# Two-layer hybrid attention and recurrence network forward pass with split-precision matmuls

A Trainium2 kernel in Tile, and a series of changes to it. Each change is traced through the code, then its result is given.

The kernel keeps the residual stream in `x_t` and runs mixers, feed-forward parts and hybrid attention blocks over 256 tokens. Weights stream from `wpk` as 1024-column sub-blocks, which `new_sub` splits into a high part `h` and a low part `l`; `projT` and `projV` accumulate three products of weight and activation parts in PSUM tiles of tag `pp`. ScalarE and VectorE evacuate those tiles, apply norms, gates and softmax, and split the results again for the next projection. Large activations rotate through 13 slots of tag `a8`, two-column temporaries through 8 slots of tag `w2`. Semaphores follow from the traced reads and writes, and a slot passes to the next tile of its tag only when every access to the earlier one is done.

## The inputs

The reference program's inputs, by name, type and shape:

~~~text
x: float32 [1, 256, 2048]
positions: int32 [1, 256]
mix_pre_g: float32 [2, 2048]
mix_post_g: float32 [2, 2048]
ffn_pre_g: float32 [2, 2048]
ffn_post_g: float32 [2, 2048]
ffn_up: float32 [2, 2048, 8192]
ffn_conv_w: float32 [2, 3, 8192]
ffn_conv_b: float32 [2, 8192]
ffn_down: float32 [2, 4096, 2048]
ab_w_in: float32 [1, 2048, 5200]
pool_w: float32 [1, 4, 256, 256]
pool_b: float32 [1, 4, 256]
pool_scale: float32 [1, 1024]
ab_w_out: float32 [1, 2048, 2048]
cd_w_in: float32 [1, 2048, 2880]
q_norm_g: float32 [1, 512]
w_q_up: float32 [1, 512, 1536]
kv_norm_g: float32 [1, 256]
w_kv_up: float32 [1, 256, 2048]
lru_conv_w: float32 [1, 4, 1024]
lru_conv_b: float32 [1, 1024]
lru_wa: float32 [1, 8, 128, 128]
lru_ba: float32 [1, 1024]
lru_wx: float32 [1, 8, 128, 128]
lru_bx: float32 [1, 1024]
lru_lambda: float32 [1, 1024]
cd_w_out: float32 [1, 2048, 2048]
norm_g_2: float32 [2, 2048]
w_in_2: float32 [2, 2048, 7700]
fox_fb_2: float32 [2, 4]
diff_lam_2: float32 [2, 4, 64]
diff_norm_g_2: float32 [2, 128]
gla_wa2_2: float32 [2, 16, 256]
gla_ba_2: float32 [2, 256]
gla_norm_g_2: float32 [2, 128]
w_out_2: float32 [2, 2048, 2048]
final_norm_g_2: float32 [2048]
~~~

## The kernel

This version passes the check below. Parts that the changes do not touch are left out, as marked.

~~~python
import math
from contextlib import ExitStack
import numpy as np
import concourse.bass as bass
import concourse.tile as tile
from concourse import mybir
from concourse._compat import with_exitstack
F32 = mybir.dt.float32
F32R = mybir.dt.float32r
I32 = mybir.dt.int32
U8 = mybir.dt.uint8
AF = mybir.ActivationFunctionType
OP = mybir.AluOpType
P = 128
T = 256
DM = 2048
KT = DM // P
DFF = 4096
NEG = -3.0e38
TAKEN = -3.3e38
OFF = -1.0e30
EPS = 1e-6
MAGIC = float(0x5F3759DF)
N_SUB = 899
EVAC = 200
ATT = -60
SEG = {}
_o = 0
for _n, _w in (("fox_q", 512), ("fox_k", 512), ("fox_v", 512), ("fox_f", 4), ("fox_g", 512),
               ("diff_q", 512), ("diff_k", 512), ("diff_v", 512), ("diff_g", 512),
               ("moba_q", 512), ("moba_k", 512), ("moba_v", 512), ("moba_g", 512),
               ("gla_q", 256), ("gla_k", 256), ("gla_v", 512), ("gla_a", 16), ("gla_g", 512)):
    SEG[_n] = _o
    _o += _w
PRM = {}
_o = 0
for _n, _w in ([(f"{g}{l}", 16) for g in ("mix_pre", "mix_post", "ffn_pre", "ffn_post", "norm2_") for l in (0, 1)]
               + [("final", 16)]
               + [(f"fcw{l}", 192) for l in (0, 1)] + [(f"fcb{l}", 64) for l in (0, 1)]
               + [("pool_b", 8), ("pool_s", 8), ("qng", 4), ("kvg", 2), ("lcw", 32), ("lcb", 8),
                  ("lba", 8), ("lbx", 8), ("llam", 8)]
               + [(f"{g}{l}", w) for l in (0, 1) for g, w in (("gba", 2), ("dng", 1), ("gng", 1), ("ffb", 1))]):
    PRM[_n] = (_o, _w)
    _o += _w
NPRM = _o
CST = {}
# ... lines 47 to 50 left out
NCST = _o
# ... lines 52 to 58 left out
def kernel_body(
# ... lines 60 to 63 left out
    pos: bass.AP,
    prm: bass.AP,
    cst: bass.AP,
    cst2: bass.AP,
# ... lines 68 to 72 left out
):
    nc = tc.nc
    PS = bass.MemoryType.PSUM
    cp = ctx.enter_context(tc.tile_pool(name="cp", bufs=1))
    ap_ = ctx.enter_context(tc.tile_pool(name="actp", bufs=13))
    rawp = ctx.enter_context(tc.tile_pool(name="rawp", bufs=5))
    hlp = ctx.enter_context(tc.tile_pool(name="hlp", bufs=4))
    wk = ctx.enter_context(tc.tile_pool(name="wk", bufs=8))
    sm = ctx.enter_context(tc.tile_pool(name="sm", bufs=6))
    pp = ctx.enter_context(tc.tile_pool(name="pp", bufs=4, space=PS))
    pa = ctx.enter_context(tc.tile_pool(name="pa", bufs=4, space=PS))
    V, S, G, TE = nc.vector, nc.scalar, nc.gpsimd, nc.tensor
    def a8(dt=F32, shape=None):
        return ap_.tile(shape or [P, 8, T], dt, tag="a8", name="a8")
    def w2(dt=F32, shape=None):
        return wk.tile(shape or [P, 2, T], dt, tag="w2", name="w2")
    def small(n, tag="s8", dt=F32):
        return sm.tile([P, n], dt, tag=tag, name=tag)
    prm_t = cp.tile([P, NPRM], F32, name="prm_t")
    cst_t = cp.tile([P, NCST], F32, name="cst_t")
    x_t = cp.tile([P, KT, T], F32, name="x_t")
    def pc(name, i=0, n=1):
        o, w = PRM[name]
        return prm_t[:, o + i : o + i + n]
    def cc(name):
        o, w = CST[name]
        return cst_t[:, o : o + w]
    raw0 = [rawp.tile([P, 1024], F32, tag="raw", name="raw") for _ in range(5)]
    with tc.high_priority(offset=3000):
        nc.sync.dma_start(x_t[:, 0:1], xT[:, 0:1])
        nc.sync.dma_start(prm_t[:, 0:32], prm[:, 0:32])
        nc.sync.dma_start(raw0[0][:, 0:256], wpk[0][:, 0:256])
        nc.sync.dma_start(raw0[0][:, 256:], wpk[0][:, 256:])
        nc.sync.dma_start(x_t[:, 1:3], xT[:, 1:3])
        nc.sync.dma_start(raw0[1], wpk[1])
        nc.sync.dma_start(raw0[2], wpk[2])
        nc.sync.dma_start(x_t[:, 3:8], xT[:, 3:8])
        nc.sync.dma_start(raw0[3], wpk[3])
        nc.sync.dma_start(raw0[4], wpk[4])
        nc.sync.dma_start(x_t[:, 8:16], xT[:, 8:16])
    nc.sync.dma_start(cst_t, cst)
    nc.sync.dma_start(prm_t[:, 32:], prm[:, 32:])
    ident = cc("ident")
    ones = cc("ones")
    ws = {"u": 8, "n": 0}
    def new_sub():
        with tc.high_priority(offset=3000):
            n = ws["n"]
            if n < len(raw0):
                r = raw0[n]
            else:
                r = rawp.tile([P, 1024], F32, tag="raw", name="raw")
                nc.sync.dma_start(r, wpk[n])
            h = hlp.tile([P, 1024], F32R, tag="h", name="h")
            l = hlp.tile([P, 1024], F32R, tag="l", name="l")
            for a in (slice(0, 256), slice(256, 1024)) if n == 0 else (slice(0, 1024),):
                S.activation(out=h[:, a], in_=r[:, a], func=AF.Copy)
                V.tensor_tensor(out=l[:, a], in0=r[:, a], in1=h[:, a].bitcast(F32), op=OP.subtract)
            ws["h"], ws["l"], ws["u"] = h, l, 0
            ws["n"] = n + 1
    def blk(key, units=1):
        if ws["u"] == 8:
            new_sub()
        u = ws["u"]
        assert u + units <= 8
        plan.append((ws["n"] - 1, u, key))
        ws["u"] = u + units
        return ws["h"][:, u * P : (u + units) * P], ws["l"][:, u * P : (u + units) * P]
    def projT(ks, cols, key, xs, evac, hooks={}, hold=False):
        nb = (len(cols) + 1) // 2
        pts = [pp.tile([P, 2, T], F32, tag="pp", name="pp") for _ in range(nb)]
        for i, k in enumerate(ks):
            if i in hooks:
                hooks[i]()
            xh, xl = xs(k)
            last = i == len(ks) - 1
            cs = []
            for ci, c in enumerate(cols):
                h, l = blk(key(k, c))
                o = pts[ci // 2][:, ci % 2]
                TE.matmul(o, h, xh, start=(i == 0 and ci % 2 == 0), stop=False, skip_group_check=True)
                TE.matmul(o, l, xh, start=False, stop=False, skip_group_check=True)
                cs.append((o, h))
                if len(cols) <= 2:
                    TE.matmul(o, h, xl, start=False, stop=last, skip_group_check=True)
            if len(cols) > 2:
                for o, h in cs:
                    TE.matmul(o, h, xl, start=False, stop=last, skip_group_check=True)
        def evacs():
            with tc.high_priority(offset=EVAC):
                for b in range(nb):
                    evac(b, pts[b])
        if hold:
            return evacs
        evacs()
    def projV(ks, key, xs, evac):
        pts = [pp.tile([P, 512], F32, tag="pp", name="pp") for _ in range(2)]
        for i, k in enumerate(ks):
            xh, xl = xs(k)
            h, l = blk(key(k), 4)
            last = i == len(ks) - 1
            for q in range(2):
                sl = slice(q * P, q * P + P)
                TE.matmul(pts[q], xh[:, sl], h, start=(i == 0), stop=False, skip_group_check=True)
                TE.matmul(pts[q], xh[:, sl], l, start=False, stop=False, skip_group_check=True)
                TE.matmul(pts[q], xl[:, sl], h, start=False, stop=last, skip_group_check=True)
        with tc.high_priority(offset=EVAC):
            for q in range(2):
                evac(q, pts[q])
    def split(val, hi, lo):
        S.activation(out=hi, in_=val, func=AF.Copy)
        V.tensor_tensor(out=lo, in0=val, in1=hi.bitcast(F32), op=OP.subtract)
    eps_t = cp.tile([P, 1], F32, name="eps_t")
    V.memset(eps_t, 4.0 * EPS)
    def rsqrt(ss, n, width):
        y = small(n, "ny")
        V.tensor_scalar(out=y, in0=ss, scalar1=4.0 / width, scalar2=4.0 * EPS, op0=OP.mult, op1=OP.add)
        p = small(n, "nr")
        S.activation(out=p, in_=ss, func=AF.Sqrt, scale=4.0 / width, bias=eps_t)
        iy = small(n, "ny")
        V.reciprocal(out=iy, in_=y)
# ... lines 194 to 197 left out
        r = sm.tile([P, n], F32, tag="rc", name="rc")
        V.tensor_tensor(out=r, in0=a, in1=b, op=OP.add)
        return r
    def sqrt_ready(after):
        S.activation(out=small(1, "nr"), in_=after, func=AF.Sqrt, scale=0.0, bias=eps_t)
    def col_sums(sqs, ps=None, last=True):
        first = ps is None
        if first:
            ps = pa.tile([P, 2], F32, tag="pa", name="pn")
        for i, a in enumerate(sqs):
            for q in range(2):
                TE.matmul(ps[:, q : q + 1], a[:, q * P : q * P + P], ones[:, 0:1], start=(first and q == 0 and i == 0),
                          stop=(last and i == len(sqs) - 1), skip_group_check=True)
        return ps
    def rstd_sums(sqs, n):
        return rsqrt(col_sums(sqs), 2, n)
    def rstd_rows(r):
        pb = pa.tile([P, T], F32, tag="pa", name="pn")
        for q in range(2):
            dg = sm.tile([P, P], F32, tag="dg", name="dg", bufs=2)
            V.tensor_scalar(out=dg, in0=ident, scalar1=r[:, q : q + 1], scalar2=None, op0=OP.mult)
            TE.matmul(pb[:, q * P : q * P + P], ones, dg, start=(q == 0), stop=True, skip_group_check=True)
        return pb
    def to_sb(pb):
        rb = sm.tile([P, 2, T], F32, tag="rb", name="rb", bufs=3)
        S.activation(out=rb[:, 0], in_=pb, func=AF.Copy)
        S.activation(out=rb[:, 1], in_=pb, func=AF.Copy)
        return rb
    def rstd_sb(sqs, n):
        r = rstd_sums(sqs, n)
        return r, to_sb(rstd_rows(r))
    class XS:
        def __init__(self, gname):
            self.g = gname
            self.h = [a8(F32R) for _ in range(2)]
            self.l = [a8(F32R) for _ in range(2)]
            self.acc = w2()
        def add(self, k, n=2):
            for j in range(k, k + n):
                hi, lo = self.h[j // 8][:, j % 8], self.l[j // 8][:, j % 8]
                S.activation(out=hi, in_=x_t[:, j], func=AF.Copy, scale=pc(self.g, j))
                V.scalar_tensor_tensor(out=lo, in0=x_t[:, j], scalar=pc(self.g, j), in1=hi.bitcast(F32),
                                       op0=OP.mult, op1=OP.subtract)
        def squares(self):
            for k in range(0, KT, 2):
                sq = w2() if k else self.acc
                S.activation(out=sq, in_=x_t[:, k : k + 2], func=AF.Square)
                if k:
                    V.tensor_tensor(out=self.acc, in0=self.acc, in1=sq, op=OP.add)
        def hooks(self, held):
            def sums():
                self.rc = rstd_sums([self.acc[:, 0], self.acc[:, 1]], DM)
            def rows():
                self.rb = to_sb(rstd_rows(self.rc))
            return {3: sums, 9: rows, 11: held}
        def __call__(self, k):
            return self.h[k // 8][:, k % 8], self.l[k // 8][:, k % 8]
    class Post:
        def __init__(self, gname):
            self.g = gname
            self.m = None
        def evac(self, c, ps):
            last, n = c == KT - 1, 1 if c >= KT - 2 else 2
            if c == 0:
                self.m = [a8() for _ in range(2)]
                self.acc = w2()
            with tc.high_priority(offset=20000 if last else 0):
                sq = w2() if c else self.acc
                S.activation(out=sq[:, 0:n], in_=ps[:, 0:n], func=AF.Square)
                if last:
                    self.sq = sq[:, 0]
                elif c:
                    V.tensor_tensor(out=self.acc[:, 0:n], in0=self.acc[:, 0:n], in1=sq[:, 0:n], op=OP.add)
            for j in range(n):
                V.tensor_scalar(out=self.m[(c + j) // 8][:, (c + j) % 8], in0=ps[:, j],
                                scalar1=pc(self.g, c + j), scalar2=None, op0=OP.mult)
        def mid(self):
            self.ps = col_sums([self.acc[:, 0], self.acc[:, 1]], last=False)
        def finish(self, nxt):
            with tc.high_priority(offset=20000):
                pb = rstd_rows(rsqrt(col_sums([self.sq], self.ps), 2, DM))
            rb = sm.tile([P, T], F32, tag="rb1", name="rb1", bufs=1)
            for k in range(0, KT, 2):
                with tc.high_priority(offset=20000 if k < 4 else 3000 - 24 * k):
                    t = w2()
                    w = 1 if k < 4 else 2
                    for j in range(k, k + 2, w):
                        e = slice(j % 8, j % 8 + w)
                        V.tensor_tensor(out=t[:, j - k : j - k + w], in0=self.m[j // 8][:, e],
                                        in1=(pb if k < 4 else rb).unsqueeze(1).to_broadcast([P, w, T]), op=OP.mult)
                        V.tensor_tensor(out=x_t[:, j : j + w], in0=x_t[:, j : j + w], in1=t[:, j - k : j - k + w], op=OP.add)
                    nxt.add(k)
                    if k == 0:
                        S.activation(out=rb, in_=pb, func=AF.Copy)
            nxt.squares()
    def out_proj(key, korder, xs, evac, wide=6, mid=None):
        if wide:
            projT(korder, list(range(wide)), key, xs, lambda b, ps: evac(2 * b, ps))
        for c in list(range(wide, 14, 2)) + [14, 15]:
            projT(korder, [c, c + 1] if c < 14 else [c], key, xs, lambda b, ps, c=c: evac(c, ps),
                  {len(korder) // 2: mid} if mid and c == 15 else {})
    QS = (slice(0, P), slice(P, 3 * P))
# ... lines 300 to 315 left out
    def pipeline(n, first, second, depth=2):
        held = []
        for i in range(n):
            held.append(first(i))
            if i >= depth:
                second(i - depth, held[i - depth])
        for i in range(max(n - depth, 0), n):
            second(i, held[i])
    def p_trans(p, dst):
        ps = pa.tile([P, 3 * P], F32, tag="pa", name="pa")
        for i in range(3):
            TE.transpose(ps[:, i * P : i * P + P], p[:, i * P : i * P + P], ident)
        V.tensor_copy(dst, ps)
    def av_T(pt, v0, v1, o, start):
        TE.matmul(o, v0, pt[:, 0 : 2 * P], start=start, stop=False, skip_group_check=True)
        TE.matmul(o[:, P : 2 * P], v1, pt[:, 2 * P : 3 * P], start=False, stop=True, skip_group_check=True)
    def ev_mul(dst, xsn):
        def f(b, ps):
            V.tensor_tensor(out=dst[:, 2 * b : 2 * b + 2], in0=ps, in1=xsn.rb, op=OP.mult)
        return f
    def mixer0(xs, post):
        W = lambda k, c: ("ab_w_in", 0, k * P, ((c, P),))
        KS = range(KT)
# ... lines 339 to 346 left out
        wiT = sm.tile([P, 2, 16], F32, tag="wi", name="wi", bufs=1)
        def ev_misc(b, ps):
            V.tensor_tensor(out=kid[0:64, 0], in0=ps[0:64, 0], in1=xs.rb[0:64, 0], op=OP.mult)
            V.tensor_tensor(out=misc[:, 0], in0=ps[:, 0], in1=xs.rb[:, 0], op=OP.mult)
            nc.sync.dma_start(kid[64:128, 0], kid[0:64, 0])
            pt = pa.tile([P, 2, P], F32, tag="pa", name="pa")
            for q in range(2):
                TE.transpose(pt[:, q], misc[:, 0, q * P : q * P + P], ident)
            V.tensor_scalar(out=wiT, in0=pt[:, :, 64:80], scalar1=1.0 / 32.0, scalar2=None, op0=OP.mult)
# ... lines 356 to 358 left out
        def index_scores(q):
            nk = P * (q + 1)
            acc = sc[:, QS[q]]
            for g in range(4):
                pts = [pa.tile([P, 2, T], F32, tag="pa", name="pa") for _ in range(2)]
# ... lines 364 to 394 left out
        def scores(h):
            ps = pa.tile([P, 3 * P], F32, tag="pa", name="pa")
            TE.matmul(ps[:, QS[0]], qT[:, h, 0:P], kT[:, h, 0:P], start=True, stop=True, skip_group_check=True)
            TE.matmul(ps[:, QS[1]], qT[:, h, P:T], kT[:, h, :], start=False, stop=True, skip_group_check=True)
            return smax(ps, mb, 128.0 ** -0.5)[0]
# ... lines 400 to 430 left out
            def ev_pool(b, ps, g=g):
                t = w2()
                for j in range(2):
                    V.tensor_scalar(out=t[:, j], in0=ps[:, j], scalar1=pc("pool_b", 2 * g + j),
                                    scalar2=pc("pool_s", 2 * g + j), op0=OP.add, op1=OP.mult)
                split(t, mh[1][:, 2 * g : 2 * g + 2], ml[1][:, 2 * g : 2 * g + 2])
            projT(range(2), [0, 1], lambda k, c, g=g: ("pool_w", 0, g * 256 + k * P, ((c * P, P),)),
                  lambda k, g=g: (ph[:, 2 * g + k], pl[:, 2 * g + k]), ev_pool)
        for h in range(0, 8, 2):
            o = pa.tile([P, 2, T], F32, tag="pa", name="pa")
# ... lines 441 to 474 left out
    def mixer1(xs, post):
        KS = range(KT)
# ... lines 477 to 482 left out
        def rec_input(j, hooks={}):
            projT(KS, [832 + P * j, 832 + P * j + P], lambda k, c: ("cd_w_in", 0, k * P, ((c, P),)), xs,
                  lambda b, ps: ev_mul(xr, xs)(j // 2, ps), hooks)
        def rec_conv(j):
            for n in (j, j + 1):
                S.activation(out=xc[:, n], in_=xr[:, n], func=AF.Identity, scale=pc("lcw", 24 + n), bias=pc("lcb", n))
                for d in (1, 2, 3):
                    V.scalar_tensor_tensor(out=xc[:, n, d:], in0=xr[:, n, : T - d], scalar=pc("lcw", 8 * (3 - d) + n),
                                           in1=xc[:, n, d:], op0=OP.mult, op1=OP.add)
            split(xc[:, j : j + 2], xch[:, j : j + 2], xcl[:, j : j + 2])
# ... lines 493 to 500 left out
        for i in range(6):
            g = pc("qng", i) if i < 4 else pc("kvg", i - 4)
            S.activation(out=ch[:, i], in_=z[:, i], func=AF.Copy, scale=g)
            V.scalar_tensor_tensor(out=cl[:, i], in0=z[:, i], scalar=g, in1=ch[:, i].bitcast(F32),
# ... lines 505 to 509 left out
        pi_ = w2(I32, [P, T])
        nc.sync.dma_start(pi_, pos.to_broadcast([P, T]))
        ang, rt = w2(), w2()
        tab = w2()
# ... lines 514 to 517 left out
        BIG = 12582912.0
# ... lines 519 to 528 left out
                V.tensor_scalar(out=a, in0=a, scalar1=math.pi / 2, scalar2=None, op0=OP.add)
            V.tensor_scalar(out=a, in0=a, scalar1=3.1415925, scalar2=-3.1415925, op0=OP.min, op1=OP.max)
            S.activation(out=a, in_=a, func=AF.Sin)
        V.tensor_scalar(out=tab[:, 1], in0=tab[:, 1], scalar1=cc("sgn"), scalar2=None, op0=OP.mult)
        rec_input(6)
        rec_conv(4)
        kr = w2()
        projT(KS, [6], kz, xs, lambda b, ps: V.tensor_tensor(out=kr[:, 0], in0=ps[:, 0], in1=xs.rb[:, 0], op=OP.mult))
        rec_conv(6)
        gr, gi = a8(), a8()
        def rec_gate(n):
            def ev_g(b, ps):
                S.activation(out=gr[:, n], in_=ps[:, 0], func=AF.Sigmoid, bias=pc("lba", n))
                S.activation(out=gi[:, n], in_=ps[:, 1], func=AF.Sigmoid, bias=pc("lbx", n))
            projT([n], ["lru_wa", "lru_wx"], lambda k, c: (c, 0, k * P, ((0, P),)),
                  lambda k: (xch[:, k], xcl[:, k]), ev_g)
        for n in range(6):
            rec_gate(n)
        xq = lambda k: (ch[:, k], cl[:, k])
        xk = lambda k: (ch[:, 4 + k], cl[:, 4 + k])
        qn, kn = a8(), a8()
        qrs = a8()
        qr, qsw = qrs[:, 0:4], qrs[:, 4:8]
        kq = lambda k, c: ("w_q_up", 0, k * P, c)
        for h in range(0, 8, 2):
            projT(range(4), [((h * 192, P),), ((h * 192 + 192, P),)], kq, xq,
                  lambda b, ps, h=h: V.tensor_tensor(out=qn[:, h : h + 2], in0=ps, in1=rqb, op=OP.mult))
        rec_gate(6)
        rec_gate(7)
        for i in range(0, 4, 2):
            projT(range(4), [((384 * j + 128, 64), (384 * j + 320, 64)) for j in (i, i + 1)], kq, xq,
                  lambda b, ps, i=i: V.tensor_tensor(out=qr[:, i : i + 2], in0=ps, in1=rqb, op=OP.mult))
        nc.sync.dma_start(kr[64:128, 0], kr[0:64, 0])
        for a, b in ((0, 32), (32, 0), (64, 96), (96, 64)):
            nc.sync.dma_start(kr[a : a + 32, 1], kr[b % 64 : b % 64 + 32, 0])
            nc.sync.dma_start(qsw[a : a + 32], qr[b : b + 32])
        for v, w, n in ((kr[:, 0:1], kr[:, 1:2], 1), (qr, qsw, 4)):
            V.tensor_tensor(out=v, in0=v, in1=tab[:, 0:1].to_broadcast([P, n, T]), op=OP.mult)
            V.tensor_tensor(out=w, in0=w, in1=tab[:, 1:2].to_broadcast([P, n, T]), op=OP.mult)
            V.tensor_tensor(out=v, in0=v, in1=w, op=OP.add)
        kk = lambda k, c: ("w_kv_up", 0, k * P, c)
        for h in range(0, 8, 2):
            projT(range(2), [((h * 256, P),), ((h * 256 + 256, P),)], kk, xk,
                  lambda b, ps, h=h: V.tensor_tensor(out=kn[:, h : h + 2], in0=ps, in1=rkb, op=OP.mult))
        vt = a8(shape=[P, 2, 1024])
        for n in range(2):
            projV(range(2), lambda k, n=n: ("w_kv_up", 0, k * P, tuple((h * 256 + P, P) for h in range(4 * n, 4 * n + 4))),
                  xk, lambda q, ps, n=n: S.activation(out=vt[:, q, 512 * n : 512 * n + 512], in_=ps, func=AF.Copy,
                                                      scale=rkc[:, q : q + 1]))
        lam = pc("llam", 0, 8)
        sp = sm.tile([P, 4, 8], F32, tag="sp", name="sp", bufs=1)
        V.scalar_tensor_tensor(out=sp[:, 0], in0=lam, scalar=-1.0, in1=lam, op0=OP.mult, op1=OP.max)
# ... lines 581 to 585 left out
        V.memset(sp[:, 2], 2.0 / 17.0)
        for n in (15, 13, 11, 9, 7, 5, 3, 1):
            V.tensor_tensor(out=sp[:, 2], in0=sp[:, 2], in1=sp[:, 1], op=OP.mult)
            V.tensor_scalar(out=sp[:, 2], in0=sp[:, 2], scalar1=2.0 / n, scalar2=None, op0=OP.add)
        V.tensor_tensor(out=sp[:, 2], in0=sp[:, 2], in1=sp[:, 0], op=OP.mult)
        V.tensor_scalar(out=sp[:, 3], in0=lam, scalar1=-1.0, scalar2=0.0, op0=OP.mult, op1=OP.max)
        V.tensor_tensor(out=sp[:, 3], in0=sp[:, 3], in1=sp[:, 2], op=OP.add)
        V.tensor_scalar(out=sp[:, 2], in0=sp[:, 3], scalar1=8.0, scalar2=None, op0=OP.mult)
        V.tensor_scalar(out=sp[:, 3], in0=sp[:, 3], scalar1=-8.0, scalar2=None, op0=OP.mult)
        mh, ml = [a8(F32R), None], [a8(F32R), None]
        ob = {}
        def scores(hh):
            r = slice(64 * (hh % 2), 64 * (hh % 2) + 64)
            ps = pa.tile([P, 3 * P], F32, tag="pa", name="pa")
            for q in range(2):
                sl, nk = slice(q * P, q * P + P), P * (q + 1)
                TE.matmul(ps[:, QS[q]], qn[:, hh, sl], kn[:, hh, 0:nk], start=(q == 0), stop=False,
                          skip_group_check=True)
                TE.matmul(ps[:, QS[q]], qr[r, hh // 2, sl], kr[r, 0, 0:nk], start=False, stop=True,
                          skip_group_check=True)
            return smax(ps, cc("chunk"), 192.0 ** -0.5)[0]
        def values(hh, p):
            pt = w2(shape=[P, 3 * P])
            p_trans(p, pt)
            if hh % 2 == 0:
                ob[0] = pa.tile([P, 2, T], F32, tag="pa", name="pa")
            av_T(pt, vt[:, 0, hh * P : hh * P + P], vt[:, 1, hh * P : hh * P + P], ob[0][:, hh % 2], hh % 2 == 0)
            if hh % 2:
                split(ob[0], mh[0][:, hh - 1 : hh + 1], ml[0][:, hh - 1 : hh + 1])
        pipeline(8, scores, values)
        gy = a8()
        def y_gate(j):
            def ev_y(b, ps):
                t = w2()
                V.tensor_tensor(out=t, in0=ps, in1=xs.rb, op=OP.mult)
                S.activation(out=gy[:, j : j + 2], in_=t, func=AF.Gelu_apprx_tanh)
            projT(KS, [1856 + P * j, 1856 + P * j + P], lambda k, c: ("cd_w_in", 0, k * P, ((c, P),)), xs, ev_y)
        y_gate(0)
        y_gate(2)
        mh[1], ml[1] = a8(F32R), a8(F32R)
        for n in range(0, 8, 2):
            V.tensor_tensor(out=gi[:, n : n + 2], in0=gi[:, n : n + 2], in1=xc[:, n : n + 2], op=OP.mult)
        for n in range(8):
            S.activation(out=xc[:, n], in_=gr[:, n], func=AF.Tanh, scale=sp[:, 2, n : n + 1])
        for n in range(8):
            S.activation(out=gr[:, n], in_=gr[:, n], func=AF.Exp, scale=sp[:, 3, n : n + 1])
        for n in range(0, 8, 2):
            t = w2()
# ... lines 634 to 654 left out
    def hybrid(l, xs, consts, nxt, mid=None):
        cA, cE = consts
        KS = range(KT)
        WI = "w_in_2"
        def c2(name):
            o, w = C2[name]
            return cA[:, o : o + w]
# ... lines 662 to 670 left out
        def ev0(b, ps):
            if b == 0:
                for j in range(2):
                    V.scalar_tensor_tensor(out=gq[:, j], in0=ps[:, j], scalar=0.125, in1=xs.rb[:, j],
                                           op0=OP.mult, op1=OP.mult)
            elif b == 1:
                V.tensor_tensor(out=gk, in0=ps, in1=xs.rb, op=OP.mult)
            else:
                V.tensor_tensor(out=misc[:, 0], in0=ps[:, 0], in1=xs.rb[:, 0], op=OP.mult)
        held = projT(KS, list(range(5)), lambda k, c: (WI, l, k * P, G0[c]), xs, ev0, hold=True)
        qkt = [a8()]
        def qk_proj(nm, o, hooks={}):
            qk = qkt[-1]
            c = SEG[nm] + P * (o % 4)
            projT(KS, [c, c + P], key, xs, lambda b, ps: ev_mul(qk, xs)(o // 2, ps), hooks)
# ... lines 686 to 689 left out
        pz = pa.tile([P, 2, T], F32, tag="pa", name="pa")
# ... lines 691 to 702 left out
        for z, t in zs:
            S.activation(out=t, in_=t, func=AF.Ln, bias=1.0)
        for z, t in zs:
            V.scalar_tensor_tensor(out=z, in0=z, scalar=0.0, in1=t, op0=OP.min, op1=OP.subtract)
        cf = w2(shape=[64, T])
        V.tensor_tensor_scan(out=cf, data0=ones[0:64, 0:1].to_broadcast([64, T]), data1=zf, initial=0.0,
                             op0=OP.mult, op1=OP.add)
# ... lines 710 to 714 left out
        def value(name):
            vt = w4 = a8(shape=[P, 2, 512])
            projV(KS, lambda k: (WI, l, k * P, ((SEG[name], 512),)), xs,
                  lambda q, ps: S.activation(out=vt[:, q], in_=ps, func=AF.Copy, scale=xs.rc[:, q : q + 1]))
            return vt
        oT = [a8(), a8()]
        def norm_trans(ob, n2, g, dst):
            ss = small(4)
            for i in range(2):
                for q in range(2):
                    t = w2(shape=[P, P])
                    S.activation(out=t, in_=ob[:, i, q], func=AF.Square, accum_out=ss[:, 2 * i + q : 2 * i + q + 1])
            r = rsqrt(ss, 4, 128)
            on = w2(shape=[P, 4, P])
            for i in range(2):
                for q in range(2):
                    V.tensor_scalar(out=on[:, 2 * i + q], in0=ob[:, i, q], scalar1=r[:, 2 * i + q : 2 * i + q + 1],
                                    scalar2=None, op0=OP.mult)
            ps = pa.tile([P, 2, T], F32, tag="pa", name="pa")
            for i in range(2):
                for q in range(2):
                    TE.transpose(ps[:, i, q * P : q * P + P], on[:, 2 * i + q], ident)
            V.tensor_scalar(out=dst, in0=ps, scalar1=g, scalar2=None, op0=OP.mult)
        gv = value("gla_v")
        gacc = [aux1[:, 512 * i : 512 * i + 512].rearrange("p (a t) -> p a t", a=4) for i in range(2)]
        qe = aux1[:, 1024:1536].rearrange("p (a t) -> p a t", a=2)
        st = aux2[:, 0:768].rearrange("p (c a t) -> p c a t", c=3, a=2)
        cum = w2()
        for j in range(2):
            for c in range(0, T, 64):
                V.tensor_tensor_scan(out=cum[:, j, c : c + 64], data0=ones[:, 0:1].to_broadcast([P, 64]),
                                     data1=zt[:, j, c : c + 64], initial=0.0, op0=OP.mult, op1=OP.add)
        IT = 1.0 / 16.0
        for i in range(2):
            G.memset(gacc[i], 0.0)
        def gla_level(lv, qf, kf, later=-250):
            mk = c2("mask")[:, lv * 32 : lv * 32 + 32].bitcast(U8)
            pts = [pa.tile([P, 4, P], F32, tag="pa", name="pa") for _ in range(2)]
            for h in range(4):
                e, j = h % 2, h // 2
                r = slice(64 * e, 64 * e + 64)
                for q in range(2):
                    sl = slice(q * P, q * P + P)
                    with tc.high_priority(offset=later):
                        TE.matmul(pts[e][:, 2 * j + q], kf[r, j, sl], qf[r, j, sl], start=(j == 0 and q == 0),
                                  stop=True, skip_group_check=True)
            for e in range(2):
                V.copy_predicated(out=gacc[e], mask=mk.unsqueeze(1).to_broadcast([P, 4, P]), data=pts[e])
        gla_level(0, gq, gk)
        for lv, h in enumerate((1, 2, 4, 8, 16, 32)):
            E_ = w2()
# ... lines 766 to 785 left out
        kps = pa.tile([P, 2, T], F32, tag="pa", name="pa")
# ... lines 787 to 792 left out
        el = sm.tile([P, 2, 4], F32, tag="el", name="el", bufs=1)
        V.tensor_copy(el, ec4[:, :, :, 63])
        for c in range(3):
            rows = slice(64 * (c % 2), 64 * (c % 2) + 64)
            q = c // 2
            sp_ = pa.tile([P, 2, P], F32, tag="pa", name="pa")
# ... lines 799 to 808 left out
        for e in range(2):
            ob = pa.tile([P, 2, 2, P], F32, tag="pa", name="pa")
# ... lines 811 to 831 left out
        lam = sm.tile([P, 2], F32, tag="lam", name="lam", bufs=1)
# ... lines 833 to 851 left out
        def dscores(h):
            pr = []
            for e in range(2):
                r = slice(64 * e, 64 * e + 64)
                ps = pa.tile([P, 3 * P], F32, tag="pa", name="pa")
# ... lines 857 to 868 left out
        def dvalues(h, p1):
            i = h % 2
            if i == 0:
                ob[0] = pa.tile([P, 2, 2, P], F32, tag="pa", name="pa")
# ... lines 873 to 883 left out
        mh, ml = [a8(F32R) for _ in range(2)], [a8(F32R) for _ in range(2)]
        def gate(nm, j):
            hs = (j, j + 1) if nm != "gla_g" else (j // 2, j // 2 + 2)
            k0 = 4 * ("fox_g", "diff_g", "moba_g", "gla_g").index(nm) + j
            def ev_gate(b, ps):
                t = w2()
                V.tensor_tensor(out=t, in0=ps, in1=xs.rb, op=OP.mult)
                t2 = w2()
                S.activation(out=t2, in_=t, func=AF.Silu)
                e = slice(k0 % 8, k0 % 8 + 2)
                V.tensor_tensor(out=t, in0=t2, in1=oT[k0 // 8][:, e], op=OP.mult)
                split(t, mh[k0 // 8][:, e], ml[k0 // 8][:, e])
            projT(KS, [SEG[nm] + P * h for h in hs], key, xs, ev_gate)
        for kind, slot in (("fox", 0), ("moba", 1)):
            if kind == "moba":
                qk_proj("moba_q", 2)
            qk_proj(kind + "_k", 4)
            qk_proj(kind + "_k", 6)
            qk = qkt[-1]
            if kind == "moba":
                sw = a8()
                for a, b in ((0, 16), (16, 0)):
                    nc.sync.dma_start(sw[a : a + 16], qk[b : b + 16])
                rM = c2("ropeM").rearrange("p (a t) -> p a t", a=2)
                for i in (4, 0):
                    s8 = slice(i, i + 4)
                    V.tensor_tensor(out=qk[0:32, s8], in0=qk[0:32, s8], in1=rM[0:32, 0:1].to_broadcast([32, 4, T]), op=OP.mult)
                    V.tensor_tensor(out=sw[0:32, s8], in0=sw[0:32, s8], in1=rM[0:32, 1:2].to_broadcast([32, 4, T]), op=OP.mult)
                    V.tensor_tensor(out=qk[0:32, s8], in0=qk[0:32, s8], in1=sw[0:32, s8], op=OP.add)
            vt = value(kind + "_v")
            def fscores(h, qk=qk, kind=kind):
                ps = pa.tile([P, 3 * P], F32, tag="pa", name="pa")
                for q in range(2):
                    sl, nk = slice(q * P, q * P + P), P * (q + 1)
                    TE.matmul(ps[:, QS[q]], qk[:, h, sl], qk[:, 4 + h, 0:nk], start=(q == 0), stop=(kind == "moba"),
                              skip_group_check=True)
                    if kind == "fox":
                        TE.matmul(ps[:, QS[q]], Am[0:64, h, sl], Bm[0:64, h, 0:nk], start=False, stop=True,
                                  skip_group_check=True)
                return smax(ps, causal, 128.0 ** -0.5)[0]
            def fvalues(h, p, vt=vt, slot=slot):
                pt = w2(shape=[P, 3 * P])
                p_trans(p, pt)
                if h % 2 == 0:
                    ob[0] = pa.tile([P, 2, T], F32, tag="pa", name="pa")
                av_T(pt, vt[:, 0, h * P : h * P + P], vt[:, 1, h * P : h * P + P], ob[0][:, h % 2], h % 2 == 0)
                if h % 2:
                    V.tensor_copy(oT[slot][:, h - 1 : h + 1], ob[0])
            if kind == "fox":
                qkt.append(a8())
                qk_proj("moba_q", 0)
            else:
                gate("fox_g", 0)
                gate("fox_g", 2)
            pipeline(4, fscores, fvalues)
        for nm in ("diff_g", "gla_g", "moba_g"):
            for j in range(0, 4, 2):
                gate(nm, j)
        krow = list(range(12)) + [12, 14, 13, 15]
        ko = lambda k, c: ("w_out_2", l, krow[k] * P, ((c * P, P),))
        def ev_out(c, ps):
            n = 1 if c >= 14 else 2
            V.tensor_tensor(out=x_t[:, c : c + n], in0=x_t[:, c : c + n], in1=ps[:, 0:n], op=OP.add)
            nxt(c, n)
        sqrt_ready(ml[1][:, 7, 0:1].bitcast(F32))
        out_proj(ko, list(range(8)) + list(range(12, 16)) + list(range(8, 12)), lambda k: (mh[k // 8][:, k % 8], ml[k // 8][:, k % 8]), ev_out, mid=mid)
    def dump():
        nc.sync.dma_start(out, x_t)
    class Last:
        def __init__(self):
            self.acc = w2()
            self.y = [a8() for _ in range(2)]
        def add(self, k, n):
            with tc.high_priority(offset=20000 if k == KT - 1 else 0):
                sq = w2() if k else self.acc
                S.activation(out=sq[:, 0:n], in_=x_t[:, k : k + n], func=AF.Square)
                if k == KT - 1:
                    self.sq = sq[:, 0]
                elif k:
                    V.tensor_tensor(out=self.acc[:, 0:n], in0=self.acc[:, 0:n], in1=sq[:, 0:n], op=OP.add)
            for j in range(k, k + n):
                S.activation(out=self.y[j // 8][:, j % 8], in_=x_t[:, j], func=AF.Copy, scale=pc("final", j))
        def mid(self):
            self.ps = col_sums([self.acc[:, 0], self.acc[:, 1]], last=False)
        def finish(self):
            rb = rstd_rows(rsqrt(col_sums([self.sq], self.ps), 2, DM))
            for k, n in ((0, 1), (1, 3), (4, 4), (8, 4), (12, 2), (14, 2)):
                y = self.y[k // 8][:, k % 8 : k % 8 + n]
                V.tensor_tensor(out=y, in0=y, in1=rb.unsqueeze(1).to_broadcast([P, n, T]), op=OP.mult)
                nc.sync.dma_start(out[:, k : k + n], y)
    def chain():
        xs = XS("mix_pre0")
        for k in range(0, KT, 2):
            xs.add(k)
        xs.squares()
        for l in range(2):
            post = Post(f"mix_post{l}")
            (mixer0 if l == 0 else mixer1)(xs, post)
            xs = XS(f"ffn_pre{l}")
            post.finish(xs)
# ... lines 984 to 1008 left out
    def put(name, a):
        o, w = CST[name]
        cst[:, o : o + w] = a
# ... lines 1012 to 1022 left out
    def put2(name, a):
        o, w = C2[name]
        cst2[0, :, o : o + w] = a
    causal = np.where(s <= q, 0.0, OFF)
    put2("causal", np.concatenate([causal[:P, :P], causal[P:, :]], axis=1))
    def rope(rot, period):
        half = rot // 2
        inv = (500000.0 ** (-np.arange(0, rot, 2) / rot)).astype(np.float32)
        ang = (np.arange(T, dtype=np.float32)[None, :] * inv[:, None]).astype(np.float64)
        tab = np.zeros((P, 2, T))
        tab[:, 0] = 1.0
        for b in range(0, P, period):
            tab[b : b + half, 0] = np.cos(ang)
            tab[b + half : b + rot, 0] = np.cos(ang)
            tab[b : b + half, 1] = -np.sin(ang)
            tab[b + half : b + rot, 1] = np.sin(ang)
        return tab.reshape(P, 2 * T)
# ... lines 1040 to 1054 left out
    def put(name, a):
        o, w = PRM[name]
        a = np.asarray(a, dtype=np.float32).reshape(w, P).T
        prm[:, o : o + w] = a
# ... lines 1059 to 1112 left out
_SHAPES = {
# ... lines 1114 to 1116 left out
def kernel(**inputs):
# ... lines 1118 to 1120 left out
    args = [nc.dram_tensor(f"in_{n}_dram", s, dt, kind="ExternalInput").ap() for n, (s, dt) in _SHAPES.items()]
    args.append(nc.dram_tensor("out_0_dram", (P, KT, T), F32, kind="ExternalOutput").ap())
# ... lines 1123 to 1130 left out
~~~

## The check

Each version is built for the chip and then run in the instruction-level simulator with its race detector on. The run must end, and the outputs must be finite and agree with the reference within bounds. A version can fail by a data race (a PSUM bank conflict among them), a semaphore race, a deadlock, NaN or inf, wrong values, a read of memory that it has not written, or a refusal by the build. The simulator fills memory that was never written with NaN and refuses most reads of bytes that still belong to an earlier tile. Tile gives a tile its slot at its first write; tiles of one tag take their slots in the order in which the code first writes them, while other ready work may be reordered; a deadlock over slots is found when the kernel is built.

## Change 1, to the kernel above

~~~diff
--- before.py
+++ after.py
@@ -22,8 +22,7 @@
 EPS = 1e-6
 MAGIC = float(0x5F3759DF)
 N_SUB = 899
-EVAC = 200
-ATT = -60
+EVAC = 600
 SEG = {}
 _o = 0
 for _n, _w in (("fox_q", 512), ("fox_k", 512), ("fox_v", 512), ("fox_f", 4), ("fox_g", 512),
@@ -110,8 +109,8 @@
         nc.sync.dma_start(raw0[3], wpk[3])
         nc.sync.dma_start(raw0[4], wpk[4])
         nc.sync.dma_start(x_t[:, 8:16], xT[:, 8:16])
-    nc.sync.dma_start(cst_t, cst)
-    nc.sync.dma_start(prm_t[:, 32:], prm[:, 32:])
+        nc.sync.dma_start(cst_t, cst)
+        nc.sync.dma_start(prm_t[:, 32:], prm[:, 32:])
     ident = cc("ident")
     ones = cc("ones")
     ws = {"u": 8, "n": 0}
@@ -249,7 +248,7 @@
                 self.rc = rstd_sums([self.acc[:, 0], self.acc[:, 1]], DM)
             def rows():
                 self.rb = to_sb(rstd_rows(self.rc))
-            return {3: sums, 9: rows, 11: held}
+            return {3: sums, 7: rows, 9: held}
         def __call__(self, k):
             return self.h[k // 8][:, k % 8], self.l[k // 8][:, k % 8]
     class Post:
@@ -535,15 +534,6 @@
         kr = w2()
         projT(KS, [6], kz, xs, lambda b, ps: V.tensor_tensor(out=kr[:, 0], in0=ps[:, 0], in1=xs.rb[:, 0], op=OP.mult))
         rec_conv(6)
-        gr, gi = a8(), a8()
-        def rec_gate(n):
-            def ev_g(b, ps):
-                S.activation(out=gr[:, n], in_=ps[:, 0], func=AF.Sigmoid, bias=pc("lba", n))
-                S.activation(out=gi[:, n], in_=ps[:, 1], func=AF.Sigmoid, bias=pc("lbx", n))
-            projT([n], ["lru_wa", "lru_wx"], lambda k, c: (c, 0, k * P, ((0, P),)),
-                  lambda k: (xch[:, k], xcl[:, k]), ev_g)
-        for n in range(6):
-            rec_gate(n)
         xq = lambda k: (ch[:, k], cl[:, k])
         xk = lambda k: (ch[:, 4 + k], cl[:, 4 + k])
         qn, kn = a8(), a8()
@@ -553,8 +543,6 @@
         for h in range(0, 8, 2):
             projT(range(4), [((h * 192, P),), ((h * 192 + 192, P),)], kq, xq,
                   lambda b, ps, h=h: V.tensor_tensor(out=qn[:, h : h + 2], in0=ps, in1=rqb, op=OP.mult))
-        rec_gate(6)
-        rec_gate(7)
         for i in range(0, 4, 2):
             projT(range(4), [((384 * j + 128, 64), (384 * j + 320, 64)) for j in (i, i + 1)], kq, xq,
                   lambda b, ps, i=i: V.tensor_tensor(out=qr[:, i : i + 2], in0=ps, in1=rqb, op=OP.mult))
@@ -566,6 +554,15 @@
             V.tensor_tensor(out=v, in0=v, in1=tab[:, 0:1].to_broadcast([P, n, T]), op=OP.mult)
             V.tensor_tensor(out=w, in0=w, in1=tab[:, 1:2].to_broadcast([P, n, T]), op=OP.mult)
             V.tensor_tensor(out=v, in0=v, in1=w, op=OP.add)
+        gr, gi = a8(), a8()
+        def rec_gate(n):
+            def ev_g(b, ps):
+                S.activation(out=gr[:, n], in_=ps[:, 0], func=AF.Sigmoid, bias=pc("lba", n))
+                S.activation(out=gi[:, n], in_=ps[:, 1], func=AF.Sigmoid, bias=pc("lbx", n))
+            projT([n], ["lru_wa", "lru_wx"], lambda k, c: (c, 0, k * P, ((0, P),)),
+                  lambda k: (xch[:, k], xcl[:, k]), ev_g)
+        for n in range(4):
+            rec_gate(n)
         kk = lambda k, c: ("w_kv_up", 0, k * P, c)
         for h in range(0, 8, 2):
             projT(range(2), [((h * 256, P),), ((h * 256 + 256, P),)], kk, xk,
@@ -592,6 +589,8 @@
         V.tensor_tensor(out=sp[:, 3], in0=sp[:, 3], in1=sp[:, 2], op=OP.add)
         V.tensor_scalar(out=sp[:, 2], in0=sp[:, 3], scalar1=8.0, scalar2=None, op0=OP.mult)
         V.tensor_scalar(out=sp[:, 3], in0=sp[:, 3], scalar1=-8.0, scalar2=None, op0=OP.mult)
+        for n in range(4, 8):
+            rec_gate(n)
         mh, ml = [a8(F32R), None], [a8(F32R), None]
         ob = {}
         def scores(hh):
~~~

The change raises `EVAC` to 600, deletes `ATT`, puts the `cst_t` and `prm_t` loads in the high-priority block, runs the `rows` and `held` hooks earlier, and issues `rec_gate` later in two groups. Two things are to be checked: whether the 13 `a8` slots cover all tiles live while `xch` and `xcl` await the last `rec_gate`, and whether `xs.rb` is written before `held` reads it.

`actp` has `bufs=13`. First writes under `a8` now run `qn`, `qrs` (through `qr`), `gr`, `gi`, then `kn`. When `kn` is due, these tiles still have readers ahead: two `xs.h` and two `xs.l` in `y_gate`; `xc` in the `gi` product; `xch` and `xcl` in `for n in range(4, 8):`; `ch` and `cl` through `xk`; and `qn`, `qrs`, `gr`, `gi`. The allocations of `xc`, `xch`, `xcl`, `ch` and `cl` are not printed; taken as `a8` tiles, as their column counts suggest, they bring the count to 4 + 1 + 2 + 2 + 4 = 13, so `kn` waits.

The four `kn` projections fill one `pp` tile each, and only evacuations into `kn` empty them, so all 4 `pp` slots are held. `projV` gets none, and `ch` and `cl` stay. The last gates and `y_gate` need `pp` tiles after `projV`, so `xch`, `xcl`, `gr`, `gi`, `xc` and `xs` stay; `scores` needs `kn` before `qn` and `qrs` can go.

In `hooks`, `rows` at 7 sets `self.rb` before `held` at 9, so that read is ordered. The circle through `kn` stays closed, and no slot can be given.

Verdict: it deadlocks.

Result: the version deadlocked.

~~~text
DeadlockException: Deadlock detected!
Tile a8_11671 (needed by I-11937, InstTensorTensor from kernel.py::569) is waiting for a slot of tag 'a8' (without tag= or offset=, a tile's tag is its name) of pool 'actp' (bufs=13); all of that tag's slots are held by a8_10468, a8_10469, a8_10470, a8_10471, a8_10580, a8_10581, a8_10582, a8_11162, a8_11163, a8_11670, a8_11672, a8_11880, a8_11881.
Tile pp_11993 (needed by I-11995, InstMatmult from kernel.py::175) is waiting for a slot of tag 'pp' (without tag= or offset=, a tile's tag is its name) of pool 'pp' (bufs=4); all of that tag's slots are held by pp_11924, pp_11938, pp_11958, pp_11972.
[cut]
~~~

## Change 2, to the kernel above

~~~diff
--- before.py
+++ after.py
@@ -553,8 +553,6 @@
         for h in range(0, 8, 2):
             projT(range(4), [((h * 192, P),), ((h * 192 + 192, P),)], kq, xq,
                   lambda b, ps, h=h: V.tensor_tensor(out=qn[:, h : h + 2], in0=ps, in1=rqb, op=OP.mult))
-        rec_gate(6)
-        rec_gate(7)
         for i in range(0, 4, 2):
             projT(range(4), [((384 * j + 128, 64), (384 * j + 320, 64)) for j in (i, i + 1)], kq, xq,
                   lambda b, ps, i=i: V.tensor_tensor(out=qr[:, i : i + 2], in0=ps, in1=rqb, op=OP.mult))
~~~

The change deletes the calls `rec_gate(6)` and `rec_gate(7)` that stood between the `qn` and `qr` projections in `mixer1`. Two things are to be checked: whether every column of `gr` and `gi` that the later multiply, `Tanh` and `Exp` loops read has been written, and whether the blocks that `blk` records in `plan` still agree with `N_SUB` and the packed `wpk`.

The writers of `gr` and `gi` are the two activations in `ev_g`, one column `n` per `rec_gate(n)`. The calls left are those of `for n in range(6):`, so columns 0 to 5 are written. The loop with `in0=gi[:, n : n + 2]` runs n = 0, 2, 4, 6, and its last trip reads columns 6 and 7 of `gi`. `gi` holds a reused `a8` slot, and in those two columns the bytes still belong to the slot's previous tile.

The `Tanh` on `gr[:, 6]` has the same fault. It overwrites `xc[:, 6]`, which the `gi` product reads as `in1`, so it must follow that product, and the read of `gi` is met first.

Each dropped call took two blocks through `blk`, so later entries of `plan` move by 4 units. The 4-unit blocks of `projV` still satisfy `assert u + units <= 8`, since `u` keeps its remainder modulo 4, and `wpk[n]` is indexed no further than before. The read of unwritten `gi` columns remains.

Verdict: it reads memory that it has not written, or goes out of bounds.

Result: the version read memory that it had not written, or went out of bounds.

~~~text
RuntimeError: Attempt to read data for sbuf tensor a8_11671 (id: 1385) accessed memory that's potentially conflicting with
  - a8_8733 (line 86, id: 1045)
~~~

## Change 3, to the kernel above

~~~diff
--- before.py
+++ after.py
@@ -150,14 +150,10 @@
             for ci, c in enumerate(cols):
                 h, l = blk(key(k, c))
                 o = pts[ci // 2][:, ci % 2]
+                last = i == len(ks) - 1
                 TE.matmul(o, h, xh, start=(i == 0 and ci % 2 == 0), stop=False, skip_group_check=True)
-                TE.matmul(o, l, xh, start=False, stop=False, skip_group_check=True)
-                cs.append((o, h))
-                if len(cols) <= 2:
-                    TE.matmul(o, h, xl, start=False, stop=last, skip_group_check=True)
-            if len(cols) > 2:
-                for o, h in cs:
-                    TE.matmul(o, h, xl, start=False, stop=last, skip_group_check=True)
+                TE.matmul(o, h, xl, start=False, stop=False, skip_group_check=True)
+                TE.matmul(o, l, xh, start=False, stop=last, skip_group_check=True)
         def evacs():
             with tc.high_priority(offset=EVAC):
                 for b in range(nb):
~~~

The change makes `projT` issue all three products of each column together, with `l` times `xh` last and carrying `stop`, for any number of columns. Two things are to be checked: whether the single `start` per `pp` tile precedes every product of both columns in that bank, and whether each column still sums the same three products from `h` and `l` tiles that are still live.

A `pp` tile `[P, 2, T]` in F32 takes 2 × 256 × 4 = 2048 bytes per partition, one PSUM bank. `start` is set only for `i == 0` and even `ci`, on `h` times `xh`, which is the first product issued into that tile. The Trainium skill, page "PSUM — Partial Sum Buffer", states that such a matmul clears the written-bits of the whole bank. The odd column's first product therefore finds its bits clear and overwrites, and every later product adds. Tile keeps two writes to one bank of a tile in the order in which the code makes them, and the page "TensorE: Matmul & The Clock Gate" has matmuls completing in program order, so the one `start` precedes both columns' products.

Each column and `k` still gets `h`·`xh`, `h`·`xl` and `l`·`xh` once; only the order of the fp32 additions differs. `blk` is called in the same column order, so `plan` is unchanged. All three reads of a block now come before the next `blk`, so no `h` is kept back in `cs`. The last product carries `stop=last`, and the evacuation follows it.

Verdict: it passes the check.

Result: the version passed the check.

## Change 4, on top of change 3

~~~diff
--- before.py
+++ after.py
@@ -22,8 +22,7 @@
 EPS = 1e-6
 MAGIC = float(0x5F3759DF)
 N_SUB = 899
-EVAC = 200
-ATT = -60
+EVAC = 600
 SEG = {}
 _o = 0
 for _n, _w in (("fox_q", 512), ("fox_k", 512), ("fox_v", 512), ("fox_f", 4), ("fox_g", 512),
@@ -110,8 +109,8 @@
         nc.sync.dma_start(raw0[3], wpk[3])
         nc.sync.dma_start(raw0[4], wpk[4])
         nc.sync.dma_start(x_t[:, 8:16], xT[:, 8:16])
-    nc.sync.dma_start(cst_t, cst)
-    nc.sync.dma_start(prm_t[:, 32:], prm[:, 32:])
+        nc.sync.dma_start(cst_t, cst)
+        nc.sync.dma_start(prm_t[:, 32:], prm[:, 32:])
     ident = cc("ident")
     ones = cc("ones")
     ws = {"u": 8, "n": 0}
@@ -145,8 +144,6 @@
             if i in hooks:
                 hooks[i]()
             xh, xl = xs(k)
-            last = i == len(ks) - 1
-            cs = []
             for ci, c in enumerate(cols):
                 h, l = blk(key(k, c))
                 o = pts[ci // 2][:, ci % 2]
@@ -732,6 +729,7 @@
                     TE.transpose(ps[:, i, q * P : q * P + P], on[:, 2 * i + q], ident)
             V.tensor_scalar(out=dst, in0=ps, scalar1=g, scalar2=None, op0=OP.mult)
         gv = value("gla_v")
+        aux1, aux2 = a8(shape=[P, 2048]), a8(shape=[P, 2048])
         gacc = [aux1[:, 512 * i : 512 * i + 512].rearrange("p (a t) -> p a t", a=4) for i in range(2)]
         qe = aux1[:, 1024:1536].rearrange("p (a t) -> p a t", a=2)
         st = aux2[:, 0:768].rearrange("p (c a t) -> p c a t", c=3, a=2)
@@ -925,16 +923,21 @@
                 av_T(pt, vt[:, 0, h * P : h * P + P], vt[:, 1, h * P : h * P + P], ob[0][:, h % 2], h % 2 == 0)
                 if h % 2:
                     V.tensor_copy(oT[slot][:, h - 1 : h + 1], ob[0])
-            if kind == "fox":
-                qkt.append(a8())
-                qk_proj("moba_q", 0)
-            else:
-                gate("fox_g", 0)
-                gate("fox_g", 2)
             pipeline(4, fscores, fvalues)
-        for nm in ("diff_g", "gla_g", "moba_g"):
+        mh, ml = [a8(F32R) for _ in range(2)], [a8(F32R) for _ in range(2)]
+        for i, nm in enumerate(("fox_g", "diff_g", "moba_g", "gla_g")):
             for j in range(0, 4, 2):
-                gate(nm, j)
+                hs = (j, j + 1) if nm != "gla_g" else (j // 2, j // 2 + 2)
+                k0 = 4 * i + j
+                def ev_gate(b, ps, k0=k0):
+                    t = w2()
+                    V.tensor_tensor(out=t, in0=ps, in1=xs.rb, op=OP.mult)
+                    t2 = w2()
+                    S.activation(out=t2, in_=t, func=AF.Silu)
+                    e = slice(k0 % 8, k0 % 8 + 2)
+                    V.tensor_tensor(out=t, in0=t2, in1=oT[k0 // 8][:, e], op=OP.mult)
+                    split(t, mh[k0 // 8][:, e], ml[k0 // 8][:, e])
+                projT(KS, [SEG[nm] + P * h for h in hs], key, xs, ev_gate)
         krow = list(range(12)) + [12, 14, 13, 15]
         ko = lambda k, c: ("w_out_2", l, krow[k] * P, ((c * P, P),))
         def ev_out(c, ps):
@@ -942,7 +945,7 @@
             V.tensor_tensor(out=x_t[:, c : c + n], in0=x_t[:, c : c + n], in1=ps[:, 0:n], op=OP.add)
             nxt(c, n)
         sqrt_ready(ml[1][:, 7, 0:1].bitcast(F32))
-        out_proj(ko, list(range(8)) + list(range(12, 16)) + list(range(8, 12)), lambda k: (mh[k // 8][:, k % 8], ml[k // 8][:, k % 8]), ev_out, mid=mid)
+        out_proj(ko, list(range(KT)), lambda k: (mh[k // 8][:, k % 8], ml[k // 8][:, k % 8]), ev_out, mid=mid)
     def dump():
         nc.sync.dma_start(out, x_t)
     class Last:
~~~

The change alters priorities and constant loads, allocates `aux1` and `aux2` after `gla_v`, removes the loop's `qkt.append` and `qk_proj("moba_q", 0)`, moves all gates after both pipelines, and uses plain `out_proj` order. Two things are to be checked: whether the `a8` slots suffice for all live tiles including `aux1` and `aux2`, and whether `qkt[-1]` holds every `moba_q` head when `fscores` reads it.

Tag `a8` has 13 slots. Around `gacc` the printed users are two `xs.h`, two `xs.l`, `qkt[0]`, `gv`, two of `oT`, `aux1` and `aux2`, which is 10. At the gates they are four for `xs`, two of `oT` and four for the new `mh` and `ml`, again 10. The `mh` and `ml` allocated before `def gate` are no longer written and take no slot.

The version it starts from gave the `moba` pass its own tile. Now `qk = qkt[-1]` is one tile for both passes. `ev_mul` writes `dst[:, 2 * b : 2 * b + 2]` with `b` equal to `o // 2`, so in the `moba` pass `o` = 2, 4, 6 fill columns 2:4, 4:6 and 6:8. Columns 0:2 keep what `fscores` read as `fox` queries. The loop `for i in (4, 0):` rotates them, and `fscores` multiplies them with `moba` keys for heads 0 and 1.

Every byte read was written and ordered, so nothing is refused, but `fvalues` puts attention from the wrong queries into `oT[1][:, 0:2]`, and the output is wrong.

Verdict: it gives wrong values.

Result: the version gave wrong values.

~~~text
output 0 (1, 256, 2048): relative error 7.327e-01 (under 2e-2 is asked for); farthest at (0, 25, 1604): 17.31548500061035 for -12.849966049194336
~~~

## Change 5, to the kernel above

~~~diff
--- before.py
+++ after.py
@@ -929,16 +929,21 @@
                 av_T(pt, vt[:, 0, h * P : h * P + P], vt[:, 1, h * P : h * P + P], ob[0][:, h % 2], h % 2 == 0)
                 if h % 2:
                     V.tensor_copy(oT[slot][:, h - 1 : h + 1], ob[0])
-            if kind == "fox":
-                qkt.append(a8())
-                qk_proj("moba_q", 0)
-            else:
-                gate("fox_g", 0)
-                gate("fox_g", 2)
             pipeline(4, fscores, fvalues)
-        for nm in ("diff_g", "gla_g", "moba_g"):
+        mh, ml = [a8(F32R) for _ in range(2)], [a8(F32R) for _ in range(2)]
+        for i, nm in enumerate(("fox_g", "diff_g", "moba_g", "gla_g")):
             for j in range(0, 4, 2):
-                gate(nm, j)
+                hs = (j, j + 1) if nm != "gla_g" else (j // 2, j // 2 + 2)
+                k0 = 4 * i + j
+                def ev_gate(b, ps, k0=k0):
+                    t = w2()
+                    V.tensor_tensor(out=t, in0=ps, in1=xs.rb, op=OP.mult)
+                    t2 = w2()
+                    S.activation(out=t2, in_=t, func=AF.Silu)
+                    e = slice(k0 % 8, k0 % 8 + 2)
+                    V.tensor_tensor(out=t, in0=t2, in1=oT[k0 // 8][:, e], op=OP.mult)
+                    split(t, mh[k0 // 8][:, e], ml[k0 // 8][:, e])
+                projT(KS, [SEG[nm] + P * h for h in hs], key, xs, ev_gate)
         krow = list(range(12)) + [12, 14, 13, 15]
         ko = lambda k, c: ("w_out_2", l, krow[k] * P, ((c * P, P),))
         def ev_out(c, ps):
@@ -946,7 +951,7 @@
             V.tensor_tensor(out=x_t[:, c : c + n], in0=x_t[:, c : c + n], in1=ps[:, 0:n], op=OP.add)
             nxt(c, n)
         sqrt_ready(ml[1][:, 7, 0:1].bitcast(F32))
-        out_proj(ko, list(range(8)) + list(range(12, 16)) + list(range(8, 12)), lambda k: (mh[k // 8][:, k % 8], ml[k // 8][:, k % 8]), ev_out, mid=mid)
+        out_proj(ko, list(range(KT)), lambda k: (mh[k // 8][:, k % 8], ml[k // 8][:, k % 8]), ev_out, mid=mid)
     def dump():
         nc.sync.dma_start(out, x_t)
     class Last:
~~~

The change drops the loop's `qkt.append` and `qk_proj("moba_q", 0)`, issues every gate projection after both attention pipelines with newly allocated `mh` and `ml`, and gives `out_proj` its rows in plain order. Two things are to be checked: whether heads 0 and 1 of `qkt[-1]` hold `moba_q` during the `moba` pass, and whether `a8` has slots for `mh` and `ml` when the gates first write them.

`qk_proj(nm, o)` writes two columns of `qkt[-1]` starting at `o`, since `ev_mul` gets `o // 2`. In the `fox` pass `fscores` reads columns 0 to 3 of that tile as queries. With the append gone, the `moba` pass takes the same tile; `qk_proj("moba_q", 2)` replaces columns 2:4, and the two `moba_k` calls replace 4:6 and 6:8. Columns 0:2 still hold `fox` queries. They pass through the rotation, then `fscores` pairs them with `moba` keys at h = 0 and 1, and `fvalues` stores the result in `oT[1][:, 0:2]`.

After both pipelines the gates use four tiles of `xs`, two of `oT` and four for `mh` and `ml`, 10 `a8` tiles; with `cA` and `cE` that is at most 12 of the 13 `a8` slots. The `mh` and `ml` before `def gate` are never written and hold none. `ko` takes `krow[k]` with the same `k` as the activations, so plain order pairs the same rows.

The reads are all of written, ordered bytes, so two heads silently carry attention from another projection's queries, and the values leave the bounds.

Verdict: it gives wrong values.

Result: the version gave wrong values.

~~~text
output 0 (1, 256, 2048): relative error 7.327e-01 (under 2e-2 is asked for); farthest at (0, 25, 1604): 17.315534591674805 for -12.849966049194336
~~~
